# Second-layer attention: placement of the latent stream's norm and transpose, and the pool that holds its scratch tiles

A Trainium2 kernel in Tile, reviewed for correctness before it was run.

## The reference

~~~python
import math
import jax
import jax.numpy as jnp
from jax import lax
import numpy as np
D_MODEL = 1024
BATCH = 1
SEQ = 256
DEPTH = 2
GRID_W = 64
CTX_LEN = 256
QBLOCK = 128
ROPE_THETA = 10000.0
NORM_EPS = 1e-6
N_MOD = 6
MIX_WIDTH = D_MODEL
HEAD_DIM = 64
GQA_HEADS = 8
GQA_KV_HEADS = 2
GQA_GROUP = GQA_HEADS // GQA_KV_HEADS
GQA_WIDTH = GQA_HEADS * HEAD_DIM
DIFF_HEADS = 4
DIFF_QK_DIM = HEAD_DIM // 2
DIFF_V_DIM = HEAD_DIM
DIFF_WIDTH = DIFF_HEADS * DIFF_V_DIM
MLA_HEADS = 4
MLA_Q_RANK = 192
MLA_KV_RANK = 128
MLA_NOPE_DIM = 64
MLA_ROPE_DIM = 32
MLA_V_DIM = 64
MLA_WIDTH = MLA_HEADS * MLA_V_DIM
IN_SPLITS = (GQA_HEADS * HEAD_DIM, GQA_KV_HEADS * HEAD_DIM, GQA_KV_HEADS * HEAD_DIM,
             DIFF_HEADS * 2 * DIFF_QK_DIM, DIFF_HEADS * 2 * DIFF_QK_DIM, DIFF_HEADS * DIFF_V_DIM,
             MLA_Q_RANK, MLA_KV_RANK, MLA_ROPE_DIM)
IN_WIDTH = sum(IN_SPLITS)
D_FF_DENSE = 2816
N_EXPERTS = 8
TOP_K = 2
D_FF_EXPERT = 1792
kernel_name = "hybrid_diffusion_prefix_block"
def _rmsnorm(x, g):
    xf = x.astype(jnp.float32)
    y = xf * lax.rsqrt(jnp.mean(xf * xf, axis=-1, keepdims=True) + NORM_EPS)
    return (y * g.astype(jnp.float32)).astype(x.dtype)
def _modulate(h, shift, scale):
    return h * (1 + scale) + shift
def _split_cols(y):
    out, start = [], 0
    for w in IN_SPLITS:
        out.append(y[..., start:start + w])
        start += w
    return out
def _axial_rope_table(rows, cols, dim):
    quarter = dim // 4
    inv_freq = ROPE_THETA ** (-jnp.arange(quarter, dtype=jnp.float32) / quarter)
    ang = jnp.concatenate([rows[:, None] * inv_freq, cols[:, None] * inv_freq], axis=-1)
    return jnp.cos(ang)[:, None, :], jnp.sin(ang)[:, None, :]
def _rope(x, table):
    cos, sin = table[0].astype(x.dtype), table[1].astype(x.dtype)
    xr = x.reshape(*x.shape[:-1], x.shape[-1] // 2, 2)
    x1, x2 = xr[..., 0], xr[..., 1]
    return jnp.stack([x1 * cos - x2 * sin, x1 * sin + x2 * cos], axis=-1).reshape(x.shape)
def _softmax32(s, scale):
    return jax.nn.softmax(s.astype(jnp.float32) * scale, axis=-1)
def _sweep(fn, *qs):
    B, S = qs[0].shape[:2]
    nb = S // QBLOCK
    blocks = tuple(jnp.moveaxis(q.reshape(B, nb, QBLOCK, *q.shape[2:]), 1, 0) for q in qs)
    out = lax.map(lambda blk: fn(*blk), blocks)
    return jnp.moveaxis(out, 0, 1).reshape(B, S, *out.shape[3:])
def _gqa_attend(k, v):
    scale = HEAD_DIM ** -0.5
    def fn(q):
        p = _softmax32(jnp.einsum('bqhgd,bkhd->bhgqk', q, k), scale).astype(v.dtype)
        return jnp.einsum('bhgqk,bkhd->bqhgd', p, v)
    return fn
def _diff_attend(k, v, lam):
    scale = DIFF_QK_DIM ** -0.5
    def fn(q):
        p = _softmax32(jnp.einsum('bqhjd,bkhjd->bhjqk', q, k), scale)
        a = (p[:, :, 0] - lam * p[:, :, 1]).astype(v.dtype)
        return jnp.einsum('bhqk,bkhd->bqhd', a, v)
    return fn
def _mla_attend(k_nope, k_rope, v):
    scale = (MLA_NOPE_DIM + MLA_ROPE_DIM) ** -0.5
    def fn(q_nope, q_rope):
        s = jnp.einsum('bqhd,bkhd->bhqk', q_nope, k_nope) + jnp.einsum('bqhd,bkd->bhqk', q_rope, k_rope)
        p = _softmax32(s, scale).astype(v.dtype)
        return jnp.einsum('bhqk,bkhd->bqhd', p, v)
    return fn
def _gqa_mixer(lat, ctxp, gq, gk, table, need_ctx):
    q, k, v = lat
    qc, kc, vc = ctxp
    B, S = q.shape[:2]
    C = qc.shape[1]
    q = _rope(_rmsnorm(q.reshape(B, S, GQA_HEADS, HEAD_DIM), gq), table)
    k = _rope(_rmsnorm(k.reshape(B, S, GQA_KV_HEADS, HEAD_DIM), gk), table)
    v = v.reshape(B, S, GQA_KV_HEADS, HEAD_DIM)
    kc = _rmsnorm(kc.reshape(B, C, GQA_KV_HEADS, HEAD_DIM), gk)
    vc = vc.reshape(B, C, GQA_KV_HEADS, HEAD_DIM)
    fn = _gqa_attend(jnp.concatenate([kc, k], axis=1), jnp.concatenate([vc, v], axis=1))
    o = _sweep(fn, q.reshape(B, S, GQA_KV_HEADS, GQA_GROUP, HEAD_DIM)).reshape(B, S, GQA_WIDTH)
    oc = None
    if need_ctx:
        qc = _rmsnorm(qc.reshape(B, C, GQA_HEADS, HEAD_DIM), gq).reshape(B, C, GQA_KV_HEADS, GQA_GROUP, HEAD_DIM)
        oc = _gqa_attend(kc, vc)(qc).reshape(B, C, GQA_WIDTH)
    return o, oc
def _diff_mixer(lat, ctxp, lq1, lk1, lq2, lk2, g_sub, lam_init, table, need_ctx):
    q, k, v = lat
    qc, kc, vc = ctxp
    B, S = q.shape[:2]
    C = qc.shape[1]
    f32 = jnp.float32
    lam = (jnp.exp(jnp.sum(lq1.astype(f32) * lk1.astype(f32)))
           - jnp.exp(jnp.sum(lq2.astype(f32) * lk2.astype(f32))) + lam_init)
    q = _rope(q.reshape(B, S, DIFF_HEADS * 2, DIFF_QK_DIM), table).reshape(B, S, DIFF_HEADS, 2, DIFF_QK_DIM)
    k = _rope(k.reshape(B, S, DIFF_HEADS * 2, DIFF_QK_DIM), table).reshape(B, S, DIFF_HEADS, 2, DIFF_QK_DIM)
    v = v.reshape(B, S, DIFF_HEADS, DIFF_V_DIM)
    kc = kc.reshape(B, C, DIFF_HEADS, 2, DIFF_QK_DIM)
    vc = vc.reshape(B, C, DIFF_HEADS, DIFF_V_DIM)
    fn = _diff_attend(jnp.concatenate([kc, k], axis=1), jnp.concatenate([vc, v], axis=1), lam)
    o = _sweep(fn, q)
    o = (_rmsnorm(o, g_sub) * (1 - lam_init)).reshape(B, S, DIFF_WIDTH)
    oc = None
    if need_ctx:
        oc = _diff_attend(kc, vc, lam)(qc.reshape(B, C, DIFF_HEADS, 2, DIFF_QK_DIM))
        oc = (_rmsnorm(oc, g_sub) * (1 - lam_init)).reshape(B, C, DIFF_WIDTH)
    return o, oc
def _mla_mixer(lat, ctxp, g_cq, g_ckv, w_uq, w_ukv, table, need_ctx):
    cq, ckv, kr = lat
    cqc, ckvc, krc = ctxp
    B, S = cq.shape[:2]
    C = cqc.shape[1]
    def up_q(t):
        y = (_rmsnorm(t, g_cq) @ w_uq).reshape(*t.shape[:2], MLA_HEADS, MLA_NOPE_DIM + MLA_ROPE_DIM)
        return y[..., :MLA_NOPE_DIM], y[..., MLA_NOPE_DIM:]
    def up_kv(t):
        y = (_rmsnorm(t, g_ckv) @ w_ukv).reshape(*t.shape[:2], MLA_HEADS, MLA_NOPE_DIM + MLA_V_DIM)
        return y[..., :MLA_NOPE_DIM], y[..., MLA_NOPE_DIM:]
    qn, qr = up_q(cq)
    qr = _rope(qr, table)
    kn, v = up_kv(ckv)
    kr = _rope(kr[:, :, None, :], table)[:, :, 0]
    knc, vc = up_kv(ckvc)
    fn = _mla_attend(jnp.concatenate([knc, kn], axis=1), jnp.concatenate([krc, kr], axis=1),
                     jnp.concatenate([vc, v], axis=1))
    o = _sweep(fn, qn, qr).reshape(B, S, MLA_WIDTH)
    oc = None
    if need_ctx:
        qnc, qrc = up_q(cqc)
        oc = _mla_attend(knc, krc, vc)(qnc, qrc).reshape(B, C, MLA_WIDTH)
    return o, oc
def _swiglu(h, w_in, w_out):
    gate, up = jnp.split(h @ w_in, 2, axis=-1)
    return (jax.nn.silu(gate) * up) @ w_out
def _moe_swiglu(h, w_router, w_in, w_out):
    logits = (h @ w_router).astype(jnp.float32)
    top_val, top_idx = lax.top_k(logits, TOP_K)
    top_w = jax.nn.softmax(top_val, axis=-1)
    gates = jnp.sum(jax.nn.one_hot(top_idx, N_EXPERTS, dtype=jnp.float32) * top_w[..., None], axis=-2)
    gates = gates.astype(h.dtype)
    out = jnp.zeros_like(h)
    for e in range(N_EXPERTS):
        out = out + gates[..., e:e + 1] * _swiglu(h, w_in[e], w_out[e])
    return out
def setup_inputs(seed: int = 0) -> dict:
    key = jax.random.key(seed)
    ks = jax.random.split(key, 32)
    n_dense = (DEPTH + 1) // 2
    n_moe = DEPTH // 2
    f32 = jnp.float32
    def nrm(k, shape, s):
        return jax.random.normal(k, shape, f32) * s
    def gain(k, shape):
        return 1.0 + 0.1 * jax.random.normal(k, shape, f32)
    return {
        "x": nrm(ks[0], (BATCH, SEQ, D_MODEL), 1.0),
        "c": nrm(ks[1], (BATCH, D_MODEL), 1.0),
        "ctx": nrm(ks[2], (BATCH, CTX_LEN, D_MODEL), 1.0),
        "c_ctx": nrm(ks[3], (D_MODEL,), 1.0),
        "w_mod": nrm(ks[4], (DEPTH, D_MODEL, N_MOD * D_MODEL), 0.5 * D_MODEL ** -0.5),
        "b_mod": nrm(ks[5], (DEPTH, N_MOD * D_MODEL), 0.02),
        "g_attn": gain(ks[6], (DEPTH, D_MODEL)),
        "g_ffn": gain(ks[7], (DEPTH, D_MODEL)),
        "w_in": nrm(ks[8], (DEPTH, D_MODEL, IN_WIDTH), D_MODEL ** -0.5),
        "w_out": nrm(ks[9], (DEPTH, MIX_WIDTH, D_MODEL), MIX_WIDTH ** -0.5),
        "gqa_gq": gain(ks[10], (DEPTH, HEAD_DIM)),
        "gqa_gk": gain(ks[11], (DEPTH, HEAD_DIM)),
        "diff_lq1": nrm(ks[12], (DEPTH, DIFF_QK_DIM), 0.1),
        "diff_lk1": nrm(ks[13], (DEPTH, DIFF_QK_DIM), 0.1),
        "diff_lq2": nrm(ks[14], (DEPTH, DIFF_QK_DIM), 0.1),
        "diff_lk2": nrm(ks[15], (DEPTH, DIFF_QK_DIM), 0.1),
        "diff_gsub": gain(ks[16], (DEPTH, DIFF_V_DIM)),
        "mla_gcq": gain(ks[17], (DEPTH, MLA_Q_RANK)),
        "mla_gckv": gain(ks[18], (DEPTH, MLA_KV_RANK)),
        "mla_wuq": nrm(ks[19], (DEPTH, MLA_Q_RANK, MLA_HEADS * (MLA_NOPE_DIM + MLA_ROPE_DIM)), MLA_Q_RANK ** -0.5),
        "mla_wukv": nrm(ks[20], (DEPTH, MLA_KV_RANK, MLA_HEADS * (MLA_NOPE_DIM + MLA_V_DIM)), MLA_KV_RANK ** -0.5),
        "ffn_w_in": nrm(ks[21], (n_dense, D_MODEL, 2 * D_FF_DENSE), D_MODEL ** -0.5),
        "ffn_w_out": nrm(ks[22], (n_dense, D_FF_DENSE, D_MODEL), D_FF_DENSE ** -0.5),
        "moe_router": nrm(ks[23], (n_moe, D_MODEL, N_EXPERTS), D_MODEL ** -0.5),
        "moe_w_in": nrm(ks[24], (n_moe, N_EXPERTS, D_MODEL, 2 * D_FF_EXPERT), D_MODEL ** -0.5),
        "moe_w_out": nrm(ks[25], (n_moe, N_EXPERTS, D_FF_EXPERT, D_MODEL), D_FF_EXPERT ** -0.5),
        "g_final": gain(ks[26], (D_MODEL,)),
    }
def reference(x, c, ctx, c_ctx, w_mod, b_mod, g_attn, g_ffn, w_in, w_out, gqa_gq, gqa_gk,
              diff_lq1, diff_lk1, diff_lq2, diff_lk2, diff_gsub, mla_gcq, mla_gckv, mla_wuq, mla_wukv,
              ffn_w_in, ffn_w_out, moe_router, moe_w_in, moe_w_out, g_final):
    B, S, D = x.shape
    ROWS = S // GRID_W
    t = jnp.arange(ROWS * GRID_W)
    rows = (t // GRID_W).astype(jnp.float32)
    cols = (t % GRID_W).astype(jnp.float32)
    table_a = _axial_rope_table(rows, cols, HEAD_DIM)
    table_b = _axial_rope_table(rows, cols, DIFF_QK_DIM)
    table_c = _axial_rope_table(rows, cols, MLA_ROPE_DIM)
    sc = jax.nn.silu(c)
    scc = jax.nn.silu(c_ctx)
    xc = ctx
    for l in range(DEPTH):
        need_ctx = l < DEPTH - 1
        mod = (sc @ w_mod[l] + b_mod[l]).reshape(B, N_MOD, 1, D)
        modc = (scc @ w_mod[l] + b_mod[l]).reshape(N_MOD, D)
        h = _modulate(_rmsnorm(x, g_attn[l]), mod[:, 0], mod[:, 1])
        hc = _modulate(_rmsnorm(xc, g_attn[l]), modc[0], modc[1])
        p = _split_cols(h @ w_in[l])
        pc = _split_cols(hc @ w_in[l])
        oa, oac = _gqa_mixer(p[0:3], pc[0:3], gqa_gq[l], gqa_gk[l], table_a, need_ctx)
        ob, obc = _diff_mixer(p[3:6], pc[3:6], diff_lq1[l], diff_lk1[l], diff_lq2[l], diff_lk2[l],
                              diff_gsub[l], 0.8 - 0.6 * math.exp(-0.3 * l), table_b, need_ctx)
        om, omc = _mla_mixer(p[6:9], pc[6:9], mla_gcq[l], mla_gckv[l], mla_wuq[l], mla_wukv[l],
                             table_c, need_ctx)
        x = x + mod[:, 2] * (jnp.concatenate([oa, ob, om], axis=-1) @ w_out[l])
        if need_ctx:
            xc = xc + modc[2] * (jnp.concatenate([oac, obc, omc], axis=-1) @ w_out[l])
        if l % 2 == 0:
            wi, wo = ffn_w_in[l // 2], ffn_w_out[l // 2]
            ffn = lambda u: _swiglu(u, wi, wo)
        else:
            wr, wi, wo = moe_router[l // 2], moe_w_in[l // 2], moe_w_out[l // 2]
            ffn = lambda u: _moe_swiglu(u, wr, wi, wo)
        h2 = _modulate(_rmsnorm(x, g_ffn[l]), mod[:, 3], mod[:, 4])
        x = x + mod[:, 5] * ffn(h2)
        if need_ctx:
            h2c = _modulate(_rmsnorm(xc, g_ffn[l]), modc[3], modc[4])
            xc = xc + modc[5] * ffn(h2c)
    return _rmsnorm(x, g_final)
_drawn_inputs = setup_inputs
def setup_inputs(seed=0):
    import zlib
    import numpy as np
    out = dict(_drawn_inputs(seed))
    spreads = {}
    factors = {'g_attn': 2.779,
     'gqa_gq': 8.0,
     'gqa_gk': 8.0,
     'diff_lq1': 5.063,
     'diff_lk1': 4.581,
     'diff_lq2': 6.699,
     'diff_lk2': 8.0,
     'diff_gsub': 2.86,
     'mla_gcq': 8.0,
     'mla_gckv': 6.508}
    for name, (base, spread) in spreads.items():
        noise = np.random.default_rng([zlib.crc32(name.encode()), seed]).standard_normal(out[name].shape)
        drawn = base * np.exp(spread * noise) if base else spread * noise
        out[name] = jnp.asarray(drawn.astype(out[name].dtype))
    for name, factor in factors.items():
        out[name] = (out[name] * factor).astype(out[name].dtype)
    return out
~~~

## The kernel before

This version deadlocked:

~~~text
DeadlockException: Deadlock detected!
Tile hh110_8483 (needed by I-8600, InstTensorCopy from kernel.py::242) is waiting for a slot of tag 'hh0' of pool 'h1' (bufs=1); all of that tag's slots are held by hh100_8467.
Tile hh112_8485 (needed by I-8612, InstTensorCopy from kernel.py::242) is waiting for a slot of tag 'hh2' of pool 'h1' (bufs=1); all of that tag's slots are held by hh102_8469.
Tile hh111_8484 (needed by I-8602, InstTensorCopy from kernel.py::242) is waiting for a slot of tag 'hh1' of pool 'h1' (bufs=1); all of that tag's slots are held by hh101_8468.
Tile hm1014_8617 (needed by I-8620, InstActivation from kernel.py::238) is waiting for a slot of tag 'hmod' of pool 'pre1' (bufs=2); all of that tag's slots are held by hm1010_8593, hm1012_8605.
Tile hh113_8486 (needed by I-8614, InstTensorCopy from kernel.py::242) is waiting for a slot of tag 'hh3' of pool 'h1' (bufs=1); all of that tag's slots are held by hh103_8470.
Tile mckv1_8822 (needed by I-8823, InstMatmult from kernel.py::425) is waiting for a slot of tag 'tr' of pool 'psum' (bufs=2); all of that tag's slots are held by nt1014_8616, nt1016_8628.
Tile wih176842_8863 (needed by I-8865, InstTensorCopy from kernel.py::67) is waiting for a slot of tag 'wh' of pool 'w1' (bufs=4); all of that tag's slots are held by ukh1_8797, wih176800_8849, wih176802_8853, wih176840_8859.
[cut]
~~~

Parts that the change does not touch are left out, as marked.

~~~python
import math
from contextlib import ExitStack
import numpy as np
import concourse.bass as bass
import concourse.tile as tile
from concourse import mybir
F32 = mybir.dt.float32
F32R = mybir.dt.float32r
I32 = mybir.dt.int32
AF = mybir.ActivationFunctionType
ALU = mybir.AluOpType
AX = mybir.AxisListType
PSUM = bass.MemoryType.PSUM
P = 128
D = 1024
KC = D // P
NTOK = 512
SEQ = 256
GRID_W = 64
EPS = 1e-6
W_IN = 1888
FF = 2816
NE = 8
FE = 1792
C_ID = 0
C_TRI = 128
C_IOTA = 256
C_BLK = 384
C_SEL = C_BLK + 2
C_ONE = C_SEL + 6
C_R64 = C_ONE + 2
C_R32 = C_R64 + 2 * 2 * 64
C_END = C_R32 + 2 * 2 * 32
# ... lines 34 to 60 left out
class Net:
# ... lines 62 to 72 left out
    def rstd(self, pool, ss, n):
        v = self.nc.vector
        m = ss.shape[1]
        y = pool.tile([P, 40], F32, tag="rsy", name="rsy")[:, 0:m]
        t = pool.tile([P, 40], F32, tag="rst", name="rst")[:, 0:m]
# ... lines 78 to 91 left out
    def setup(self, sp):
# ... lines 93 to 95 left out
        small = sp.tile([116, P], F32, tag="small", name="small")
        q.dma_start(small[0:8, :], a["c"].rearrange("o (k p) -> (o k) p", p=P))
        q.dma_start(small[8:16, :], a["c_ctx"].rearrange("(k p) -> k p", p=P))
        self.c = cp.tile([P, C_END], F32, tag="consts", name="consts")
# ... lines 100 to 110 left out
        gcq = sp.tile([4, 96], F32, tag="gcq", name="gcq")
        q.dma_start(gcq, a["mla_gcq"].rearrange("l (k p) -> (l k) p", p=96))
        self.cols = cp.tile([P, 116], F32, tag="cols", name="cols")
        self.sc = cp.tile([P, KC, 32], F32, tag="sc", name="sc")
        self.gcqc = cp.tile([96, 4], F32, tag="gcqc", name="gcqc")
        nc.gpsimd.memset(self.sc, 0.0)
        ps = self.ps.tile([P, 512], F32, tag="tr", name="ps_small")
# ... lines 118 to 124 left out
    def setup_rows(self, sp):
# ... lines 126 to 128 left out
        self.gqk = cp.tile([P, 2, 2, 64], F32, tag="gqk", name="gqk")
# ... lines 130 to 132 left out
        self.lq = lq = sp.tile([P, 4, 2, 32], F32, tag="lq", name="lq")
# ... lines 134 to 136 left out
        self.bm = cp.tile([24, 512], F32, tag="bm", name="bm")
        q.dma_start(self.bm, a["b_mod"].rearrange("l (j n) -> (l j) n", n=512))
    def lambdas(self, sp):
        nc, cp = self.nc, self.cp
        lq = self.lq
        pr = sp.tile([P, 4, 32], F32, tag="lpr", name="lpr")
        nc.vector.tensor_tensor(out=pr[:, 0:2], in0=lq[:, 0], in1=lq[:, 1], op=ALU.mult)
        nc.vector.tensor_tensor(out=pr[:, 2:4], in0=lq[:, 2], in1=lq[:, 3], op=ALU.mult)
        ls = sp.tile([P, 4], F32, tag="lsum", name="lsum")
        nc.vector.tensor_reduce(out=ls, in_=pr, axis=AX.X, op=ALU.add)
        nc.scalar.activation(out=ls, in_=ls, func=AF.Exp)
        self.nlam = cp.tile([P, 2], F32, tag="nlam", name="nlam")
        self.gsub = cp.tile([P, 2], F32, tag="gsub", name="gsub")
# ... lines 150 to 154 left out
    def mod(self, l, m):
# ... lines 156 to 161 left out
        if m in (2, 5):
            acc = self.ps.tile([P, 512], F32, tag="mod", name=f"mod{l}{m}")
            for g in range(4):
                raw = self.rawp.tile([P, 2, D], F32, tag="raw", name=f"wm{l}{m}{g}")
# ... lines 166 to 174 left out
            self.gp[l, m] = cp.tile([P, 512], F32, tag=f"gp{m}", name=f"gp{l}{m}")
            nc.scalar.copy(out=self.gp[l, m], in_=acc)
            return
        t = cp.tile([P, KC, 2], F32, tag=f"AB{m}{l}", name=f"AB{l}{m}")
        (self.B if m in (0, 3) else self.A)[l, m] = t
        for half in range(2):
            acc = self.ps.tile([P, 512], F32, tag="mod", name=f"mod{l}{m}{half}")
            n0 = m * D + half * 512
            for g in range(2):
                raw = self.rawp.tile([P, 4, 512], F32, tag="raw", name=f"wm{l}{m}{half}{g}")
# ... lines 185 to 187 left out
            part = cp.tile([P, 512], F32, tag="part", name=f"part{l}{m}{half}")
            nc.scalar.copy(out=part, in_=acc)
            pc = self.ps.tile([P, 512], F32, tag="mod", name=f"modc{l}{m}{half}")
# ... lines 191 to 202 left out
    def gate_rows(self, pool, l, m, st):
        nc = self.nc
        t = pool.tile([P, D], F32, tag="gate", name=f"gate{l}{m}{st}")
        for half in range(2):
            ps = self.ps.tile([P, 512], F32, tag="mm", name=f"gr{l}{m}{st}{half}")
# ... lines 208 to 211 left out
    def norms(self, pool, xs, name):
        nc = self.nc
        ss = pool.tile([P, len(xs)], F32, tag="nss", name=f"ss{name}")
        out = []
        for i, x in enumerate(xs):
            xn = pool.tile([P, D], F32, tag="xn", name=f"xn{name}{i}")
            nc.vector.scalar_tensor_tensor(out=xn, in0=x, scalar=1.0, in1=x, op0=ALU.mult, op1=ALU.mult,
                                           accum_out=ss[:, i:i + 1])
            out.append(xn)
        r = self.rstd(pool, ss, D)
        for i, x in enumerate(xs):
            nc.vector.tensor_scalar(out=out[i], in0=x, scalar1=r[:, i:i + 1], scalar2=None, op0=ALU.mult)
        return out
    def norm_t(self, pre, xs, l, m, st, hh, hl):
        nc = self.nc
        n = f"{l}{m}{st}"
        xn = self.norms(pre, xs, n)
        A, B = self.A[l, m + 1], self.B[l, m]
        for k0 in range(0, KC, 2):
            ps = self.ps.tile([P, 512], F32, tag="tr", name=f"nt{n}{k0}")
            h = pre.tile([P, 512], F32, tag="hmod", name=f"hm{n}{k0}")
            for u in range(2):
                k = k0 + u
                o = slice(256 * u, 256 * u + 256)
                for i in range(2):
                    nc.tensor.transpose(ps[:, 256 * u + i * P:256 * u + (i + 1) * P], xn[i][:, k * P:(k + 1) * P], self.ident)
                nc.scalar.activation(out=h[:, o], in_=ps[:, o], func=AF.Identity,
                                     scale=A[:, k, 1 - st:2 - st], bias=B[:, k, 1 - st:2 - st])
# ... lines 240 to 243 left out
    def h_tiles(self, pool, name):
        return [[pool.tile([P, 256], F32R, tag=f"{t}{k}", name=f"{t}{name}{k}") for k in range(KC)] for t in ("hh", "hl")]
    def project(self, l, h, c0, n, use, dest):
# ... lines 247 to 249 left out
        half = step // 2
        wh, wl = [None] * KC, [None] * KC
        for k0 in range(0, KC, step):
            raw = self.rawp.tile([P, step, n], F32, tag="raw", name=f"wi{l}{c0}{k0}")
            nc.sync.dma_start(raw, w[:, k0:k0 + step, c0:c0 + n])
            for j in range(0, step, half):
                th = self.wp.tile([P, half, n], F32R, tag="wh", name=f"wih{l}{c0}{k0}{j}")
                tl = self.wp.tile([P, half, n], F32R, tag="wl", name=f"wil{l}{c0}{k0}{j}")
                self.split(raw[:, j:j + half], th, tl)
                for i in range(half):
                    wh[k0 + j + i], wl[k0 + j + i] = th[:, i], tl[:, i]
        for c, (f, t) in use.items():
            ps = self.ps.tile([P, 512], F32, tag="mm", name=f"pj{l}{c0}{c}")
            hh, hl = h[c // 2]
            sl = slice((c % 2) * P, (c % 2 + 1) * P)
            for k in range(KC):
                self.mm3(ps[:, 0:t - f], hh[k][:, sl], hl[k][:, sl], wh[k][:, f:t], wl[k][:, f:t], k == 0, k == KC - 1)
            for a, b, o in dest(c):
                nc.scalar.copy(out=o, in_=ps[:, a - f:b - f])
# ... lines 269 to 278 left out
    def rope32(self, x, c, heads, name):
        t = self.pp.tile([P, 640], F32, tag="t2", name=f"r2{name}")[:, 0:32 * heads].rearrange("p (h d) -> p h d", d=32)
        tmp = self.pp.tile([P, 640], F32, tag="t1", name=f"r1{name}")[:, 0:32 * heads].rearrange("p (h d) -> p h d", d=32)
# ... lines 282 to 284 left out
    def nat(self, kind, c, n):
        t = self.natp[c].tile([P, n], F32, tag=f"{kind}{c}", name=f"{kind}{self.l}{c}")
# ... lines 287 to 296 left out
    def gqa_tables(self):
        nc = self.nc
        tab = self.pp.tile([P, 2, 2, 2, 64], F32, tag="tabg", name=f"tabg{self.l}", bufs=1)
# ... lines 300 to 310 left out
    def gqa_prep(self, cs, with_q, tab):
        nc, l = self.nc, self.l
        nh = 10 if with_q else 2
        ss = self.pp.tile([P, 20], F32, tag="gss", name=f"gss{l}{cs[0]}")
        for i, c in enumerate(cs):
            sq = self.pp.tile([P, 640], F32, tag="t1", name=f"gsq{l}{c}").rearrange("p (h d) -> p h d", d=64)
# ... lines 317 to 323 left out
        for i, c in enumerate(cs):
            for j, (kind, f, e) in enumerate((("gq", 0, nh - 2), ("gkv", nh - 2, nh))):
# ... lines 326 to 329 left out
                t = self.pp.tile([P, 640], F32, tag="t2", name=f"gt{l}{c}{j}")[:, 0:64 * n].rearrange("p (h d) -> p h d", d=64)
                if c >= 2:
                    tmp = self.pp.tile([P, 640], F32, tag="t1", name=f"gtm{l}{c}{j}")[:, 0:64 * n].rearrange("p (h d) -> p h d", d=64)
# ... lines 333 to 356 left out
    def mla_weights(self, with_q):
        nc, l, a = self.nc, self.l, self.a
        uqh = uql = None
        if with_q:
            wuq = self.rawp.tile([P, 2, 384], F32, tag="raw", name=f"wuq{l}")
            nc.sync.dma_start(wuq[0:96], a["mla_wuq"][l].rearrange("(k p) n -> p k n", p=96))
            uqh = self.wp.tile([P, 2, 384], F32R, tag="wh", name=f"uqh{l}")
            uql = self.wp.tile([P, 2, 384], F32R, tag="wl", name=f"uql{l}")
            for k in range(2):
                self.split(wuq[0:96, k], uqh[0:96, k], uql[0:96, k], scale=self.gcqc[:, 2 * l + k:2 * l + k + 1])
        wukv = self.rawp.tile([P, 512], F32, tag="raw", name=f"wukv{l}")
        nc.sync.dma_start(wukv, a["mla_wukv"][l])
        ukh = self.wp.tile([P, 512], F32R, tag="wh", name=f"ukh{l}")
        ukl = self.wp.tile([P, 512], F32R, tag="wl", name=f"ukl{l}")
        self.split(wukv, ukh, ukl, scale=self.cols[:, 48 + l:49 + l])
        self.up = uqh, uql, ukh, ukl
    def mla_project(self, h, qcs, kcs):
        for c in kcs:
            self.n["mr", c] = self.pp.tile([P, 352], F32, tag=f"mr{c % 2 if self.l else c}", name=f"mr{self.l}{c}", bufs=1)
        self.project(self.l, h, 1536, 352, {c: (0 if c in qcs else 96, 352) for c in kcs},
                     lambda c: [(0 if c in qcs else 192, 352, self.n["mr", c][:, 0 if c in qcs else 192:352])])
    def mla_prep(self, cs, with_q):
# ... lines 379 to 381 left out
        for w, c0, n in ((0, 0, 192), (1, 192, 128)):
            if w == 0 and not with_q:
                continue
            ss = self.pp.tile([P, 2], F32, tag="mss", name=f"mss{l}{cs[0]}{w}")
            for i, c in enumerate(cs):
                x = self.n["mr", c][:, c0:c0 + n]
                t = self.pp.tile([P, 640], F32, tag="t1", name=f"msq{l}{c}{w}")
# ... lines 389 to 398 left out
        for i, c in enumerate(cs):
# ... lines 400 to 403 left out
            ps = self.ps.tile([P, 512], F32, tag="mm", name=f"mkv{l}{c}")
# ... lines 405 to 413 left out
            ps = self.ps.tile([P, 512], F32, tag="mm", name=f"mq{l}{c}")
# ... lines 415 to 420 left out
    def operand(self, name, pool, tag, src, cs, width, scale=None):
        n = len(cs) * P
        ps = self.ps.tile([P, 512], F32, tag="tr", name=name)
        for i, c in enumerate(cs):
            self.nc.tensor.transpose(ps[0:width, i * P:(i + 1) * P], src(c), self.ident)
        h = pool.tile([P, n], F32R, tag=tag, name=name + "h")
        lo = pool.tile([P, n], F32R, tag=tag, name=name + "l")
# ... lines 428 to 435 left out
    def values(self, name, src, kcs):
        v = self.ap_.tile([P, len(kcs), 2, 192], F32R, tag="v", name=name)
# ... lines 438 to 484 left out
    def attend_pair(self, name, score_fns, nk, vt, comb, finish, o):
# ... lines 486 to 488 left out
        acc = self.ps.tile([P, 512], F32, tag="pv", name=f"pv{name}")
        for hi in range(2):
            pts = [self.ap_.tile([P, nk, 256], F32R, tag=t, name=f"{t}{name}{hi}") for t in ("pth", "ptl")]
            probs = []
            for q0 in range(0, 2, per):
                ps_ = []
                for si, sf in enumerate(score_fns[hi]):
                    nm = f"{name}{hi}{q0}{si}"
                    s = self.ps.tile([P, 512], F32, tag="s", name=f"s{nm}")
                    st = self.ap_.tile([P, 4], F32, tag="st", name=f"st{nm}", bufs=8)
                    p = self.ap_.tile([P, 512], F32, tag="p", name=f"p{nm}", bufs=3)
# ... lines 500 to 519 left out
                tp = self.ps.tile([P, 512], F32, tag="tr", name=f"tp{name}{hi}{q0}")
# ... lines 521 to 533 left out
    def finish_diff(self, n, out, acc):
        nc = self.nc
        o = self.ap_.tile([P, 256], F32, tag="do", name=f"do{n}", bufs=1)
        sq = self.ap_.tile([P, 256], F32, tag="dsq", name=f"dsq{n}", bufs=1)
        nc.scalar.copy(out=o, in_=acc)
        nc.gpsimd.tensor_tensor(out=sq, in0=o, in1=o, op=ALU.mult)
        ss_ps = self.ps.tile([P, 512], F32, tag="tr", name=f"dss{n}")
# ... lines 541 to 543 left out
        ss = self.ap_.tile([P, 4], F32, tag="dss", name=f"dsc{n}")
        nc.vector.tensor_copy(ss, ss_ps[:, 0:4])
        r = self.rstd(self.ap_, ss, 64)
        rb = self.ap_.tile([P, 4, 64], F32, tag="dsq", name=f"drb{n}", bufs=1)
        nc.vector.tensor_copy(rb, r[:, :, None].to_broadcast([P, 4, 64]))
        rps = self.ps.tile([P, 512], F32, tag="tr", name=f"drs{n}")
# ... lines 550 to 553 left out
    def out_project(self, l, st, wop, oT, resid):
# ... lines 555 to 560 left out
        for n0 in range(0, D, 256):
            raw = self.rawp.tile([P, KC, 256], F32, tag="raw", name=f"wo{l}{st}{n0}")
            nc.sync.dma_start(raw, w[:, :, n0:n0 + 256])
            wh, wl = [], []
            for j in range(0, KC, 4):
                th = wop.tile([P, 4, 256], F32R, tag="wh", name=f"woh{l}{st}{n0}{j}", bufs=W_BUFS)
                tl = wop.tile([P, 4, 256], F32R, tag="wl", name=f"wol{l}{st}{n0}{j}", bufs=W_BUFS)
                self.split(raw[:, j:j + 4], th, tl)
                for i in range(4):
                    wh.append(th[:, i])
                    wl.append(tl[:, i])
            ps = self.ps.tile([P, 512], F32, tag="mm", name=f"op{l}{st}{n0}")
            for i in range(2):
                sl = slice(i * P, (i + 1) * P)
                o = ps[:, 256 * i:256 * i + 256]
                for k in range(KC):
                    self.mm3(o, oh[k][:, sl], ol[k][:, sl], wh[k], wl[k], k == 0, k == KC - 1)
                t = wop.tile([P, 512], F32, tag="ot", name=f"ot{l}{st}{n0}{i}", bufs=2)[:, 0:256]
                x = resid[i][:, n0:n0 + 256]
                nc.vector.tensor_tensor(out=t, in0=o, in1=gate[:, n0:n0 + 256], op=ALU.mult)
                nc.gpsimd.tensor_tensor(out=x, in0=x, in1=t, op=ALU.add)
    def ffn(self, st, fp, hh, hl, resid, ytags):
# ... lines 583 to 587 left out
        for g in range(FF // 256):
            raws = []
            for j in range(2):
                raw = self.rawp.tile([P, 4, 2, 256], F32, tag="raw", name=f"fi{st}{g}{j}")
# ... lines 592 to 594 left out
            rawo = self.rawp.tile([P, 2, D], F32, tag="raw", name=f"fo{st}{g}")
            nc.sync.dma_start(rawo, wo[:, 2 * g:2 * g + 2])
            ht, wos = [], []
            for f in range(2):
                wh, wl = [], []
                for j in range(2):
                    th = fp.tile([P, 4, 2, P], F32R, tag="wh", name=f"fwh{st}{g}{f}{j}", bufs=W_BUFS)
                    tl = fp.tile([P, 4, 2, P], F32R, tag="wl", name=f"fwl{st}{g}{f}{j}", bufs=W_BUFS)
                    self.split(raws[j][:, :, :, f * P:(f + 1) * P], th, tl)
                    wh.append(th)
                    wl.append(tl)
                p = self.ps.tile([P, 512], F32, tag="mm", name=f"fp{st}{g}{f}")
                for gu in range(2):
                    o = p[:, 256 * gu:256 * gu + 256]
                    for k in range(KC):
                        self.mm3(o, wh[k // 4][:, k % 4, gu], wl[k // 4][:, k % 4, gu], hh[k], hl[k], k == 0, k == KC - 1)
                s = fp.tile([P, 256], F32, tag="fs", name=f"fs{st}{g}{f}", bufs=2)
                nc.scalar.activation(out=s, in_=p[:, 0:256], func=AF.Silu)
                nc.vector.tensor_tensor(out=s, in0=s, in1=p[:, 256:512], op=ALU.mult)
                h = fp.tile([P, 256], F32R, tag="fhh", name=f"fhh{st}{g}{f}", bufs=4)
                lo = fp.tile([P, 256], F32R, tag="fhl", name=f"fhl{st}{g}{f}", bufs=4)
                self.split(s, h, lo)
                ht.append((h, lo))
            for f in range(2):
                wh = fp.tile([P, D], F32R, tag="wh", name=f"foh{st}{g}{f}", bufs=W_BUFS)
                wl = fp.tile([P, D], F32R, tag="wl", name=f"fol{st}{g}{f}", bufs=W_BUFS)
                self.split(rawo[:, f], wh, wl)
                wos.append((wh, wl))
            for c in range(2):
                sl = slice(c * P, (c + 1) * P)
                for half in range(2):
                    p = self.ps.tile([P, 512], F32, tag=ytags[yn % len(ytags)], name=f"fy{st}{g}{c}{half}")
# ... lines 627 to 630 left out
                    t = fp.tile([P, 512], F32, tag="ot", name=f"ft{st}{g}{c}{half}", bufs=2)
                    nc.vector.tensor_tensor(out=t, in0=p, in1=gate[:, o], op=ALU.mult)
                    nc.gpsimd.tensor_tensor(out=resid[c][:, o], in0=resid[c][:, o], in1=t, op=ALU.add)
    def route(self, l, mp, rp, resid):
        nc = self.nc
        c = self.c
        A, B = self.A[l, 4], self.B[l, 3]
        router = rp.tile([P, KC, NE], F32, tag="router", name="router")
        nc.scalar.dma_start(router, self.a["moe_router"][0].rearrange("(k p) e -> p k e", p=P))
        self.xnh, self.xnl = [], []
        xn = []
        for i, x in enumerate(self.norms(rp, resid, "r")):
            h = mp.tile([P, D], F32R, tag=f"xnh{i}", name=f"xnh{i}")
            lo = mp.tile([P, D], F32R, tag=f"xnl{i}", name=f"xnl{i}")
            self.split(x, h, lo)
            self.xnh.append(h)
            self.xnl.append(lo)
            xn.append(x)
        lg_ps = self.ps.tile([P, 512], F32, tag="mm", name="lgps")
        hts = []
        for k in range(KC):
            ps = self.ps.tile([P, 512], F32, tag="tr", name=f"rt{k}")
            for i in range(2):
                nc.tensor.transpose(ps[:, i * P:(i + 1) * P], xn[i][:, k * P:(k + 1) * P], self.ident)
            h = rp.tile([P, 256], F32, tag=f"rh{k}", name=f"rh{k}")
            nc.scalar.activation(out=h, in_=ps[:, 0:256], func=AF.Identity, scale=A[:, k, 0:1], bias=B[:, k, 0:1])
# ... lines 657 to 663 left out
        def t(shape, dt=F32):
            n[0] += 1
            return rp.tile([P] + shape, dt, tag=f"rt{n[0]}", name=f"rtile{n[0]}")
# ... lines 667 to 696 left out
        ps = self.ps.tile([P, 512], F32, tag="mm", name="posps")
# ... lines 698 to 704 left out
        self.pos = mp.tile([P, 2, NE], F32, tag="pos", name="pos")
        self.gates = mp.tile([P, 2, NE], F32, tag="gates", name="gates")
# ... lines 707 to 711 left out
        self.most = mp.tile([P, 1], I32, tag="most", name="most")
        v.tensor_copy(self.most, most)
    def experts(self, l, mp, xp, block, acc, first):
        nc = self.nc
        b = f"b{block}"
        A, B = self.A[l, 4], self.B[l, 3]
        iota = self.c[:, C_IOTA:C_IOTA + P][:, None, :].to_broadcast([P, NE, P])
        pos = self.pos
        if block:
            pos = xp.tile([P, 2, NE], F32, tag="pos2", name="pos2")
            nc.vector.tensor_scalar(out=pos, in0=self.pos, scalar1=-float(P * block), scalar2=None, op0=ALU.add)
        disp = []
        for i in range(2):
            d = xp.tile([P, NE, P], F32R, tag=f"disp{i}", name=f"disp{b}{i}")
            nc.vector.tensor_tensor(out=d, in0=iota, in1=pos[:, i][:, :, None].to_broadcast([P, NE, P]), op=ALU.is_equal)
            disp.append(d)
        dt = xp.tile([P, NE, 256], F32R, tag="dispT", name=f"dispT{b}")
        for e2 in range(0, NE, 2):
            ps = self.ps.tile([P, 512], F32, tag="tr", name=f"dT{b}{e2}")
# ... lines 731 to 734 left out
        gsl = xp.tile([P, NE], F32, tag="gsl", name=f"gsl{b}")
        ps = self.ps.tile([P, 512], F32, tag="tr", name=f"gs{b}")
# ... lines 737 to 742 left out
        def gather(e0):
            tiles = {(e, s): xp.tile([P, KC, P], F32R, tag=f"xe{s}", name=f"xe{b}{e}{s}", bufs=3)
                     for e in (e0, e0 + 1) for s in "hl"}
            for k0 in range(0, KC, 2):
                ps = self.ps.tile([P, 512], F32, tag="tr", name=f"ga{b}{e0}{k0}")
                tmp = xp.tile([P, 512], F32, tag="xtmp", name=f"xt{b}{e0}{k0}", bufs=1)
# ... lines 749 to 768 left out
        def load(shape, src, name):
# ... lines 770 to 772 left out
            raw = p.tile(shape, F32, tag=tag, name=name)
            nc.sync.dma_start(raw, src)
            return raw
        def up(e, half):
            w = wi[e].rearrange("(k p) (g f) -> p k g f", p=P, g=2)
            banks = [[self.ps.tile([P, 512], F32, tag=tag, name=f"gu{b}{e}{half}{tag}{j}") for j in range(2)] for tag in ("mm", "s")]
            xh, xl = xe[e]
            for k in range(KC):
                raw = load([P, 2, 896], w[:, k, :, 896 * half:896 * half + 896], f"wi{b}{e}{half}{k}")
                wh = xp.tile([P, 2, 896], F32R, tag="wh", name=f"wih{b}{e}{half}{k}", bufs=3)
                wl = xp.tile([P, 2, 896], F32R, tag="wl", name=f"wil{b}{e}{half}{k}", bufs=3)
                self.split(raw, wh, wl)
                for lhs, rhs, st in ((xh, wh, True), (xh, wl, False), (xl, wh, False)):
                    for gu in range(2):
                        for j in range(2):
                            nc.tensor.matmul(banks[gu][j][:, 0:448], lhsT=lhs[:, k], rhs=rhs[:, gu, 448 * j:448 * j + 448],
                                             start=(k == 0 and st), stop=(k == KC - 1 and lhs is xl))
            hn = xp.tile([P, 896], F32, tag="hn", name=f"hn{b}{e}{half}", bufs=2)
            for j in range(2):
                o = hn[:, 448 * j:448 * j + 448]
                nc.scalar.activation(out=o, in_=banks[0][j][:, 0:448], func=AF.Silu)
                nc.vector.tensor_tensor(out=o, in0=o, in1=banks[1][j][:, 0:448], op=ALU.mult)
            hh = xp.tile([P, 7, P], F32R, tag="hth", name=f"hth{b}{e}{half}", bufs=2)
            hl = xp.tile([P, 7, P], F32R, tag="htl", name=f"htl{b}{e}{half}", bufs=2)
            for f0, nf in ((0, 4), (4, 3)):
                ps = self.ps.tile([P, 512], F32, tag="tr", name=f"ht{b}{e}{half}{f0}")
                for f in range(nf):
                    nc.tensor.transpose(ps[:, f * P:(f + 1) * P], hn[:, (f0 + f) * P:(f0 + f + 1) * P], self.ident)
                self.split(ps[:, 0:nf * P].rearrange("p (f s) -> p f s", s=P), hh[:, f0:f0 + nf], hl[:, f0:f0 + nf])
            hts[e, half] = (hh, hl)
        def down(e, half):
            w = wo[e].rearrange("(f p) n -> p f n", p=P)
            if half == 0:
                ys[e] = [self.ps.tile([P, 512], F32, tag=t, name=f"y{b}{e}{t}") for t in ("pv", "mod")]
            hh, hl = hts.pop((e, half))
            for f0 in range(0, 7, 2):
                nf = min(2, 7 - f0)
                raw = load([P, nf, D], w[:, 7 * half + f0:7 * half + f0 + nf], f"wo{b}{e}{half}{f0}")
                wh = xp.tile([P, nf, D], F32R, tag="wh", name=f"woh{b}{e}{half}{f0}", bufs=3)
                wl = xp.tile([P, nf, D], F32R, tag="wl", name=f"wol{b}{e}{half}{f0}", bufs=3)
                self.split(raw, wh, wl)
                for j in range(nf):
                    f = f0 + j
                    for n, (lhs, rhs) in enumerate(((hh, wh), (hh, wl), (hl, wh))):
                        for o in range(2):
                            nc.tensor.matmul(ys[e][o], lhsT=lhs[:, f], rhs=rhs[:, j, 512 * o:512 * o + 512],
                                             start=(half == 0 and f == 0 and n == 0), stop=(half == 1 and f == 6 and n == 2))
            if half == 0:
                return
            yh = xp.tile([P, D], F32R, tag="yh", name=f"yh{b}{e}")
            yl = xp.tile([P, D], F32R, tag="yl", name=f"yl{b}{e}")
            for o in range(2):
                sl = slice(512 * o, 512 * o + 512)
                self.split(ys[e][o], yh[:, sl], yl[:, sl], scale=gsl[:, e:e + 1])
            for i in range(2):
                for o in range(2):
                    sl = slice(512 * o, 512 * o + 512)
                    ps = self.ps.tile([P, 512], F32, tag="tr", name=f"sc{b}{e}{i}{o}")
                    lhs = dt[:, e, i * P:(i + 1) * P]
                    nc.tensor.matmul(ps, lhsT=lhs, rhs=yh[:, sl], start=True, stop=False)
                    nc.tensor.matmul(ps, lhsT=lhs, rhs=yl[:, sl], start=False, stop=True)
                    if first and e == 0:
                        nc.vector.tensor_copy(acc[i][:, sl], ps)
                    else:
                        nc.vector.tensor_tensor(out=acc[i][:, sl], in0=acc[i][:, sl], in1=ps, op=ALU.add)
        gather(0)
        for e in range(NE):
            up(e, 0)
            if e:
                down(e - 1, 1)
            up(e, 1)
            if e % 2 == 1 and e + 1 < NE:
                gather(e + 1)
            down(e, 0)
        down(NE - 1, 1)
    def run(self):
        tc, nc = self.tc, self.nc
        CTX, LAT = 0, 1
        with ExitStack() as top:
            def pool(stack, name, bufs=1, side="left"):
                return stack.enter_context(tc.tile_pool(name=name, bufs=bufs, side=side, reuse_waits="tile"))
            self.cp = pool(top, "consts")
            self.rawp = pool(top, "raw", bufs=RAW_BUFS)
            real = top.enter_context(tc.tile_pool(name="psum", bufs=2, space=PSUM))
            class Banks:
                def tile(_, shape, dt, tag, name):
                    return real.tile(shape, dt, tag=tag, name=name, bufs=1 if tag in ("pv", "mod") else 2)
            self.ps = Banks()
            def tokens(p, st, eng):
                src = self.a["x" if st == LAT else "ctx"]
                out = []
                for c in range(2):
                    x = p.tile([P, D], F32, tag=f"x{st}{c}", name=f"x{st}{c}", bufs=1)
                    eng.dma_start(x, src[0, c * P:(c + 1) * P, :])
                    out.append(x)
                return out
            self.l = 0
            self.n = {}
            lay = ExitStack()
            natk = pool(lay, "nat0", side="right")
            op = pool(lay, "o0", side="right")
            oT = [[op.tile([P, 256], F32, tag=f"oT{k}", name=f"oT0c{k}") for k in range(KC)]]
            area = ExitStack()
            hp = pool(area, "h0")
            self.wp = pool(area, "w0", bufs=4)
            self.pp = self.limits(pool(area, "p0", bufs=2), {"t1": 1, "t2": 1, "mt": 6})
            h = []
            for st in range(2):
                h.append([[hp.tile([P, 256], F32R, tag=f"{t}{st}{k}", name=f"{t}0{st}{k}") for k in range(KC)] for t in ("hh", "hl")])
            with ExitStack() as s:
                pre = pool(s, "pre0", bufs=2, side="right")
                sp = pool(s, "setp", side="right")
                self.setup(sp)
                xs = [tokens(pre, st, nc.scalar) for st in range(2)]
                self.setup_rows(sp)
                self.lambdas(sp)
                self.mod(0, 1)
                self.mod(0, 0)
                for st in range(2):
                    self.norm_t(pre, xs[st], 0, 0, st, *h[st])
            todo = [(0, 2), (0, 4), (0, 3), (0, 5), (1, 1), (1, 0)]
            def more():
                if todo:
                    self.mod(*todo.pop(0))
            both = ((0, 1), (2, 3))
            everyone = (0, 1, 2, 3)
            with ExitStack() as s:
                natq = pool(s, "natq0", side="right")
                self.ap_ = self.limits(pool(s, "atc", bufs=2, side="right"), {"k2k": 6, "q1k": 6})
                self.natp = {}
                tab = self.gqa_tables()
                kinds = {"gq": natq, "dq": natq, "mq": natq}
                class Nat:
                    def __init__(_, c):
                        _.c = c
                    def tile(_, shape, dt, tag, name):
                        p = natq if _.c < 2 and tag[:2] in ("gq", "dq", "mq") else natk
                        return p.tile(shape, dt, tag=tag, name=name)
                self.natp = {c: Nat(c) for c in everyone}
                gqa, diff, mla = self.pairs(both[CTX], both[CTX])
                self.gqa_project(h, everyone, everyone)
                self.gqa_prep(both[CTX], True, tab)
                self.mla_project(h, everyone, everyone)
                self.attend(gqa[0:2], CTX, 2, oT[CTX])
                self.mla_prep(both[CTX], True)
                self.attend(gqa[2:4], CTX, 2, oT[CTX])
                self.diff_project(h, everyone, everyone)
                self.attend(mla, CTX, 2, oT[CTX], more)
                self.gqa_prep(both[LAT], True, tab)
                self.attend(diff, CTX, 2, oT[CTX], more)
                self.mla_prep(both[LAT], True)
                self.diff_prep(both[LAT])
            area.close()
            rcp = pool(top, "residc")
            resid = [tokens(rcp, CTX, nc.scalar)]
            op = pool(lay, "o0x", side="right")
            oT.append([op.tile([P, 256], F32, tag=f"oT{k}", name=f"oT0x{k}") for k in range(KC)])
            with ExitStack() as s:
                self.ap_ = self.limits(pool(s, "atx", bufs=2, side="right"), {"k2k": 5, "q1k": 6})
                gqa, diff, mla = self.pairs(both[LAT], everyone)
                self.attend(gqa + diff + mla, LAT, 4, oT[LAT])
                with ExitStack() as s2:
                    fp = pool(s2, "ffnc")
                    self.out_project(0, CTX, fp, oT[CTX], resid[CTX])
                    more()
                    hh, hl = self.h_tiles(fp, "fc")
                    self.norm_t(self.limits(fp, {"wh": W_BUFS, "ot": 2}, {"xn": "wh", "hmod": "ot"}), resid[CTX], 0, 3, CTX, hh, hl)
                    self.ffn(CTX, fp, hh, hl, resid[CTX], ("mod",))
                    while todo:
                        more()
            rlp = pool(top, "resid")
            resid.append(tokens(rlp, LAT, nc.scalar))
            with ExitStack() as s:
                fp = pool(s, "ffnx")
                self.out_project(0, LAT, fp, oT[LAT], resid[LAT])
                lay.close()
                hh, hl = self.h_tiles(fp, "fx")
                self.norm_t(self.limits(fp, {"wh": W_BUFS, "ot": 2}, {"xn": "wh", "hmod": "ot"}), resid[LAT], 0, 3, LAT, hh, hl)
                self.ffn(LAT, fp, hh, hl, resid[LAT], ("tr", "tr", "pv", "mod"))
            self.l = 1
            self.n = {}
            lay = ExitStack()
            natk = pool(lay, "nat1", side="right")
            self.natp = {c: natk for c in everyone}
            op = pool(lay, "o1", side="right")
            oT = [op.tile([P, 256], F32, tag=f"oT{k}", name=f"oT1{k}") for k in range(KC)]
            area = ExitStack()
            hp = pool(area, "h1")
            self.wp = pool(area, "w1", bufs=4)
            self.pp = self.limits(pool(area, "p1", bufs=2), {"t1": 1, "t2": 1, "mt": 6})
            h = []
            for st in range(2):
                h.append(self.h_tiles(hp, f"1{st}"))
            todo = [(1, 2), (1, 4), (1, 3), (1, 5)]
            with ExitStack() as s:
                with ExitStack() as s2:
                    pre = pool(s2, "pre1", bufs=2, side="right")
                    self.norm_t(pre, resid[CTX], 1, 0, CTX, *h[CTX])
                    self.norm_t(pre, resid[LAT], 1, 0, LAT, *h[LAT])
                self.ap_ = self.limits(pool(s, "at1", bufs=2, side="right"), {"k2k": 4, "q1k": 6, "v": 1})
                tab = self.gqa_tables()
                gqa, diff, mla = self.pairs(both[LAT], everyone)
                lat = both[LAT]
                self.mla_project(h, (), both[CTX])
                self.gqa_project(h, (), both[CTX])
                self.mla_prep(both[CTX], False)
                self.diff_project(h, (), both[CTX])
                self.gqa_prep(both[CTX], False, tab)
                self.gqa_project(h, lat, lat)
                self.mla_project(h, lat, lat)
                self.gqa_prep(lat, True, tab)
                self.mla_prep(lat, True)
                self.attend(gqa[0:2], LAT, 4, oT)
                self.diff_project(h, lat, lat)
                self.diff_prep(lat)
                self.attend(gqa[2:4] + diff + mla, LAT, 4, oT, more)
                while todo:
                    more()
            area.close()
            with ExitStack() as s:
                self.out_project(1, LAT, pool(s, "wo1"), oT, resid[LAT])
            lay.close()
            with ExitStack() as s:
                mp = pool(s, "moe")
                acc = [mp.tile([P, D], F32, tag=f"acc{i}", name=f"macc{i}") for i in range(2)]
                with ExitStack() as s2:
                    self.route(1, mp, pool(s2, "route", bufs=2, side="right"), resid[LAT])
                raw2 = pool(s, "raw2", bufs=RAW2_BUFS, side="right")
                self.raws = [(self.rawp, "raw")] * RAW_BUFS + [(raw2, "raw")] * RAW2_BUFS
                with ExitStack() as s2:
                    self.experts(1, mp, pool(s2, "exp"), 0, acc, True)
                over = nc.values_load(self.most[0:1, 0:1], min_val=0, max_val=SEQ)
                with tc.If(over > P):
                    with ExitStack() as s2:
                        self.experts(1, mp, pool(s2, "exp2"), 1, acc, False)
                fin = pool(s, "fin", bufs=2, side="right")
                gate = self.gate_rows(fin, 1, 5, LAT)
                gf = fin.tile([P, D], F32, tag="gf", name="gf")
                nc.scalar.dma_start(gf, self.a["g_final"][None, :].to_broadcast([P, D]))
                for i in range(2):
                    x = resid[LAT][i]
                    nc.vector.tensor_tensor(out=acc[i], in0=acc[i], in1=gate, op=ALU.mult)
                    nc.vector.tensor_tensor(out=x, in0=x, in1=acc[i], op=ALU.add)
                for i, xn in enumerate(self.norms(fin, resid[LAT], "fin")):
                    nc.vector.tensor_tensor(out=xn, in0=xn, in1=gf, op=ALU.mult)
                    nc.sync.dma_start(self.out[0, i * P:(i + 1) * P, :], xn)
    @staticmethod
    def limits(pool, sizes, names={}):
        class Limited:
            def tile(_, shape, dt, tag, name, bufs=None):
                tag = names.get(tag, tag)
                return pool.tile(shape, dt, tag=tag, name=name, bufs=bufs or sizes.get(tag))
        return Limited()
RAW_BUFS = 4
W_BUFS = 4
RAW2_BUFS = 2
_INS = ["x", "c", "ctx", "c_ctx", "w_mod", "b_mod", "g_attn", "g_ffn", "w_in", "w_out", "gqa_gq", "gqa_gk",
        "diff_lq1", "diff_lk1", "diff_lq2", "diff_lk2", "diff_gsub", "mla_gcq", "mla_gckv", "mla_wuq", "mla_wukv",
        "ffn_w_in", "ffn_w_out", "moe_router", "moe_w_in", "moe_w_out", "g_final"]
def kernel(**inputs):
    import concourse.bacc as bacc
    from concourse.bass_utils import run_bass_kernel_spmd
    nc = bacc.Bacc("TRN2", target_bir_lowering=False, num_devices=1, dynamic_dma_scratch_size=1024)
    arrays, aps = {}, {}
    given = {n: np.ascontiguousarray(inputs[n]) for n in _INS}
    given["consts"] = shape_constants()
    for name, x in given.items():
        arrays[f"in_{name}_dram"] = x
        aps[name] = nc.dram_tensor(f"in_{name}_dram", x.shape, mybir.dt.from_np(x.dtype), kind="ExternalInput").ap()
    out = nc.dram_tensor("out_0_dram", (1, SEQ, D), F32, kind="ExternalOutput").ap()
    with tile.TileContext(nc) as tc:
        Net(tc, aps, out).run()
    r = run_bass_kernel_spmd(nc, [arrays], core_ids=[0])
    return r.results[0]["out_0_dram"]
~~~

## The change

In the second layer the context and latent streams share one set of `hh`/`hl` operand tiles in pool `h1`, so that SBUF holds a single normalised stream at a time. The latent `norm_t` now runs after all three context projections have read their operands, just before the latent projections begin. The `pre1` pool is closed by then, so the large scratch tiles borrow the projection weight slots: `xn` goes into `wh` and `hmod` into `wl`, through the `limits` wrapper on `self.wp`. The arithmetic is unchanged.

~~~diff
--- before.py
+++ after.py
@@ -967,9 +967,8 @@
             with ExitStack() as s:
                 with ExitStack() as s2:
                     pre = pool(s2, "pre1", bufs=2, side="right")
                     self.norm_t(pre, resid[CTX], 1, 0, CTX, *h[CTX])
-                    self.norm_t(pre, resid[LAT], 1, 0, LAT, *h[LAT])
                 self.ap_ = self.limits(pool(s, "at1", bufs=2, side="right"), {"k2k": 4, "q1k": 6, "v": 1})
                 tab = self.gqa_tables()
                 gqa, diff, mla = self.pairs(both[LAT], everyone)
                 lat = both[LAT]
@@ -977,8 +976,9 @@
                 self.gqa_project(h, (), both[CTX])
                 self.mla_prep(both[CTX], False)
                 self.diff_project(h, (), both[CTX])
                 self.gqa_prep(both[CTX], False, tab)
+                self.norm_t(self.limits(self.wp, {}, {"xn": "wh", "hmod": "wl"}), resid[LAT], 1, 0, LAT, *h[LAT])
                 self.gqa_project(h, lat, lat)
                 self.mla_project(h, lat, lat)
                 self.gqa_prep(lat, True, tab)
                 self.mla_prep(lat, True)
~~~

## The check

The check is the build for the chip, then a run in the instruction-level simulator with its race detector on. The run must end, and the outputs must be finite and agree with the reference within bounds. The ways it can end:

A. it passes
B. a data race: two accesses to the same memory (SBUF, PSUM or DRAM) that nothing orders, a PSUM bank conflict among them
C. a semaphore race: a wait that different increments can meet, or an increment or clear that is not ordered with a wait and can change what the wait sees
D. deadlock or hang: instructions wait on each other for ever, whether the build finds the cycle, the simulator stops, or the run times out
E. NaN or inf turns up in an output or on the way
F. wrong values: finite, but they differ from the reference by more than the check allows
G. a read of memory that was never written or still holds another tile's data, or an access out of bounds
H. the build refuses the kernel: no space, an operand or instruction that the hardware rules do not allow, or a check of the builder such as low-precision accumulation
I. the chip stops the program with an error

## The review, before the run

**Old cycle.** `h_tiles` tags its tiles `f"{t}{k}"` in pool `h1` (bufs=1), so each latent `hh`/`hl` tile needs the slot of its context twin. The latent norm used to come before the context projections. Its `nt` tiles held both `tr` banks, so `mckv1` in `mla_prep` could not start. That left `ukh1` holding a `wh` slot, which stopped the context `diff_project`, the last reader of the context tiles.

**New order, walked sequentially.** Slots of one tag go out in the order of first writes, so the order is safe if every tile's needed slot is free once all earlier code has finished.
- `mla_project`, `gqa_project` and `diff_project` on `both[CTX]` all precede the moved call. `project` picks `h[c // 2]`, and later calls pass only `lat`, so `h[CTX]` has no reader after the move. Its slots can be released.
- `wh` (4 slots): `ukh1` ends with `mla_prep(both[CTX], False)` and the `diff_project` weights end with their matmuls. `xn` then takes two slots and drops them after the last transpose. The `wih` tiles of the next projection follow in order.
- `wl` (4 slots): four `hmod` tiles are written (`range(0, KC, 2)`), each freed after its split.
- `tr` (2 banks): the `nt` tiles now queue behind `mckv1` and the other context work, so the old hold is gone.
- `mr0`/`mr1` (bufs=1): the context copies are consumed in `mla_prep` before the latent `mla_project`.

**The wrapper.** `norms` and `rstd` ask for `nss`, `xn`, `rsy` and `rst`. `Limited.tile` maps `xn`, passes the rest through and lets `bufs` default to 4. The FFN pools already use the same form with `"xn": "wh"`. Pool `w1` stays open until `area.close()`. F32 tiles in a tag that also serves F32R occur in the FFN pools too.

**Space.** This is the place that deserves the least trust. A `wh` slot holds 4 KiB, times four, and the small tags add about 1.4 KiB. Estimated KiB per partition during `at1`:
- Left side: consts 14, raw 32, residuals 16, `h1` 16, `w1` 29 to 33, `p1` 17.
- Right side: `nat1` 30, `o1` 8, `at1` 45.

The total is about 207 to 211. The Trainium skill's SBUF page gives 224 KiB active on trn2, less the descriptor scratch, and the kernel sets `dynamic_dma_scratch_size=1024`. The expert phase comes to about 221 by the same count, so the attention phase is not the tightest one.

**Other slot risks not reached before.** `at1` has `v` at 1 and `k2k` at 4. This is safe if `attend` handles pairs one after another, since a pair seems to need one `v` and at most four key tiles. The body of `attend` is not shown. In the experts, two `hth` slots suffice for the order `up`, `down(e-1,1)`, `up`, `down(e,0)`. `pv` and `mod` pass from one expert to the next. `gather(e+1)` follows the last `up` on the old `xe` tiles.

**Races.** Every access in SBUF and PSUM is to a pool tile, so the framework generates the waits. The slot changes owner only on release, and no hand-written semaphore appears in the code shown.

**Uninitialised data.** `xn` is fully written by `scalar_tensor_tensor` before `tensor_scalar` rewrites it. `hmod` is written in two halves of 256. `ss` is filled column by column through `accum_out`.

**Numerics.** The inputs, `A[1,1]`, `B[1,0]` and `resid[LAT]` are the same. `resid[LAT]` is not modified before `out_project(1, …)`, and `A`/`B` for layer 1 are ready since layer 0. Values do not depend on the move.

Chances: A 66%, B 2%, C 1%, D 15%, E 1%, F 5%, G 2%, H 7%, I 1%.

Forecast: A

## The result

The version passed the check.

## Why

**The two runs.** The versions differ in one place: where the latent `norm_t` of layer 1 stands, and which pool gives it scratch. One version ended in `DeadlockException`, the other passed the check.

**The old cycle, in code order.** The context `norm_t` came first and wrote `hh100` to `hh103` and their fellows. The latent `norm_t` came next, before any context projection.
- Each latent `hh`/`hl` tile needs its context twin's slot, since `h_tiles` gives both the tag `f"{t}{k}"` in `h1` (bufs=1). The message shows `hh110` waiting for `hh100`.
- The last readers of the context tiles come later, in `self.diff_project(h, (), both[CTX])`.
- `wih176842` (layer 1, column 768, `k0` 4, `j` 2) waits for a `wh` slot. One of the four is held by the earlier `ukh1`.
- `ukh1` is held until the context `mla_prep` has used it. There `mckv1` waits for a `tr` bank.
- Both `tr` banks are held by the earlier `nt1014` and `nt1016`, of the latent norm. `hm1014`, which would read `nt1014`, waits for an `hmod` slot held by `hm1010` and `hm1012`. Those two must first be split into the waiting latent tiles.

The root is that an early tile needs a slot whose last reader is in later code.

**What the new order fixes.** The latent `norm_t` now follows every context projection. `project` takes `hh, hl = h[c // 2]`, and the calls after the move pass only `lat`, so nothing later reads `h[CTX]`. A latent `hh`/`hl` tile waits only on earlier code.

**The borrowed slots.** `self.limits(self.wp, {}, {"xn": "wh", "hmod": "wl"})` puts the scratch behind the context weights.
- The two `xn` tiles take `wh` slots and are done after the last transpose.
- `for k0 in range(0, KC, 2)` makes four `hmod` tiles, and `wl` has four slots.
- The `nt` tiles ask for `tr` after `mckv1`.
- The next `project` asks for `wh` and `wl` after the norm, so it waits on earlier work only.

**Small slips that would break it (not run).**
- With the call one step earlier in the projections, before the context `diff_project`, four `hmod` tiles would fill all of `wl`. They would wait to be split into tiles whose slots `diff_project` must release, while `diff_project` waited for `wl`. That is a deadlock even with `tr` free.
- With the call after `self.gqa_project(h, lat, lat)`, that projection would read latent tiles that nothing had written.

**Values.** `resid[LAT]` is next changed in `out_project(1, …)`, well after the norm. `A` and `B` come from `mod(1, 1)` and `mod(1, 0)`, which are in layer 0's `todo`. `pre1` closes after the context norm and the new scratch lives in `w1`, open until `area.close()`. The move changes timing and addresses, not arithmetic.

**Not settled.** The earlier message is cut, so it may hold further waiters. The pass shows that SBUF sufficed, not by how much; a `wh` slot must now hold `xn`, 4 KiB per partition. It is not shown whether the block under `tc.If(over > P)` ran.

## On a chip

Nothing shown tells how the kernel behaves or how fast it runs on a chip. The Trainium skill's page "ScalarE: Activation LUTs" reports measured `exp` errors of up to 165 ULP, and nothing shown says whether the simulator reproduces those tables, so the margin of the attention softmax and of routing near ties is open.

## The review in hindsight

The forecast was right. The deciding step was the rule "the order is safe if every tile's needed slot is free once all earlier code has finished", followed by a check of `wh`, `wl`, `tr`, `mr` and the `h1` tags against it. The old version breaks that rule at `hh110`, and the new one meets it at the tags checked.

The review read the old cycle correctly through `tr`, `ukh1` and the context `diff_project`. It also saw that four `hmod` tiles meet four `wl` slots.

One flaw is real. The figure of about 221 KiB for the expert phase was given without its terms, yet it was used to argue that the attention phase is not the tightest. The 207 to 211 KiB for attention was itemised but remained an estimate, since the run reports no sizes.

## What to carry to other kernels

When two streams share single-slot tiles, and a reader of the first stream can come to wait for a slot that the second stream's work holds, as here through `tr` and `wh`, the second stream's first write should follow the last read of the first stream in code order, counting every consumer. Walk the code once in order and ask at each first write whether earlier code alone frees the slot; a slot whose last reader comes later can close a cycle through other tags, as `tr` and `wh` did here. When scratch borrows another tag's slots, count how many tiles are live together against `bufs`, and check that the slot size, the largest tile of the tag, still fits.
